# A change to a kernel

A Trainium2 kernel in raw Bass. Each change is traced through the code before it is run; then its result is given, and at the end why.

## The inputs

From the reference program:

~~~python
D_MODEL = 1024
BATCH = 1
SEQ = 128
DEPTH = 2
DEC_BATCH = 1
DEC_SEQ = 2048
PAST_LEN = 256
GRID_W = 64
N_MIXERS = 2
N_ATTN_LAYERS = (DEPTH + 1) // 2
N_MLSTM_LAYERS = DEPTH // 2
HEAD_DIM = 64
N_HEADS = D_MODEL // HEAD_DIM
N_KV_HEADS = N_HEADS // 4
GROUP = N_HEADS // N_KV_HEADS
WINDOW = 128
QBLK = 128
KWIN = QBLK + 2 * WINDOW
ROPE_BASE = 10000.0
ATTN_Q_DIM = N_HEADS * HEAD_DIM
ATTN_KV_DIM = N_KV_HEADS * HEAD_DIM
ATTN_IN_DIM = 2 * ATTN_Q_DIM + 2 * ATTN_KV_DIM
M_HEADS = 8
M_HD = D_MODEL // M_HEADS
M_DIM = M_HEADS * M_HD
M_CHUNK = 64
M_IN_DIM = 5 * M_DIM + 4 * M_HEADS
EPS = 1e-6
kernel_name = 'hybrid_dit_swa_mlstm_step'
_drawn_inputs = setup_inputs
def setup_inputs(seed: int = 0) -> dict:
    key = jax.random.key(seed)
    ks = jax.random.split(key, 24)
    def nrm(k, shape, s):
        return s * jax.random.normal(k, shape, dtype=jnp.float32)
    D = D_MODEL
    i_bias = nrm(ks[19], (N_MLSTM_LAYERS, 2, M_HEADS), 0.1)
    f_bias = 3.0 + nrm(ks[20], (N_MLSTM_LAYERS, 2, M_HEADS), 0.5)
    b_gates = jnp.stack([i_bias[:, 0], f_bias[:, 0], i_bias[:, 1], f_bias[:, 1]], axis=1).reshape(N_MLSTM_LAYERS, 4 * M_HEADS)
    return {
        'x_prompt': nrm(ks[0], (BATCH, SEQ, D), 1.0),
        'x_sample': nrm(ks[1], (DEC_BATCH, DEC_SEQ, D), 1.0),
        'cache_k': nrm(ks[2], (DEC_BATCH, N_ATTN_LAYERS, PAST_LEN, N_KV_HEADS, HEAD_DIM), 1.0),
        'cache_v': nrm(ks[3], (DEC_BATCH, N_ATTN_LAYERS, PAST_LEN, N_KV_HEADS, HEAD_DIM), 1.0),
        'state_C': nrm(ks[4], (DEC_BATCH, N_MLSTM_LAYERS, 2, M_HEADS, M_HD, M_HD), 0.5),
        'state_n': nrm(ks[5], (DEC_BATCH, N_MLSTM_LAYERS, 2, M_HEADS, M_HD), 0.5),
        'state_m': nrm(ks[6], (DEC_BATCH, N_MLSTM_LAYERS, 2, M_HEADS), 0.5),
        'c': nrm(ks[7], (DEC_BATCH, D), 1.0),
        'c_ctx': nrm(ks[8], (D,), 1.0),
        'attn_norm_w': 1.0 + nrm(ks[9], (N_ATTN_LAYERS, D), 0.02),
        'attn_ada_w': nrm(ks[10], (N_ATTN_LAYERS, D, 3 * D), 0.5 * D ** -0.5),
        'attn_ada_b': nrm(ks[11], (N_ATTN_LAYERS, 3 * D), 0.02),
        'attn_w_in': nrm(ks[12], (N_ATTN_LAYERS, D, ATTN_IN_DIM), D ** -0.5),
        'attn_sink': nrm(ks[13], (N_ATTN_LAYERS, N_HEADS), 0.5),
        'attn_w_out': nrm(ks[14], (N_ATTN_LAYERS, ATTN_Q_DIM, D), ATTN_Q_DIM ** -0.5),
        'mlstm_norm_w': 1.0 + nrm(ks[15], (N_MLSTM_LAYERS, D), 0.02),
        'mlstm_ada_w': nrm(ks[16], (N_MLSTM_LAYERS, D, 3 * D), 0.5 * D ** -0.5),
        'mlstm_ada_b': nrm(ks[17], (N_MLSTM_LAYERS, 3 * D), 0.02),
        'mlstm_w_in': nrm(ks[18], (N_MLSTM_LAYERS, D, M_IN_DIM), D ** -0.5),
        'mlstm_b_gates': b_gates,
        'mlstm_w_out': nrm(ks[21], (N_MLSTM_LAYERS, M_DIM, D), M_DIM ** -0.5),
        'final_norm_w': 1.0 + nrm(ks[22], (D,), 0.02),
    }
def setup_inputs(seed=0):
    import zlib
    import numpy as np
    out = dict(_drawn_inputs(seed))
    spreads = {}
    factors = {'state_m': 11.548,
     'attn_norm_w': 2.898,
     'attn_sink': 64.0,
     'final_norm_w': 21.443,
     'cache_k': 8.0,
     'cache_v': 8.0,
     'state_C': 3.294,
     'state_n': 3.922}
    for name, (base, spread) in spreads.items():
        noise = np.random.default_rng([zlib.crc32(name.encode()), seed]).standard_normal(out[name].shape)
        drawn = base * np.exp(spread * noise) if base else spread * noise
        out[name] = __import__('jax').numpy.asarray(drawn.astype(out[name].dtype))
    for name, factor in factors.items():
        out[name] = (out[name] * factor).astype(out[name].dtype)
    return out
~~~

## The kernel

This version passes the check below. Parts that the changes do not touch are left out, as marked.

~~~python
import math
from contextlib import ExitStack
import concourse.bass as bass
from concourse import mybir
F32 = mybir.dt.float32
F32R = mybir.dt.float32r
BF16 = mybir.dt.bfloat16
ALU = mybir.AluOpType
ACT = mybir.ActivationFunctionType
AX = mybir.AxisListType
ds = bass.ds
P = 128
D = 1024
KT = D // P
SAMPLE = 2048
NS = SAMPLE // P
CTX = NS
NT = NS + 1
T = NT * P
PAST = 256
HD = 64
NKV = 4
# ... lines 23 to 52 left out
def at(n):
    return n + 1
class Shelf:
    def __init__(self, nc, base):
        self.nc, self.at = nc, base
# ... lines 58 to 63 left out
def first_stage(E, take, s_first_lo):
    nc = E.nc
    sem = lambda n: E.semaphore(n)
    s_ident, s_vecrows, s_wmask, s_cond, s_bias = (sem(x) for x in (
        "ident_loaded", "vec_rows_loaded", "window_mask_loaded", "cond_loaded", "bias_rows_loaded"))
    s_raw, s_whi = (sem(x) for x in ("first_w_loaded", "first_w_hi"))
# ... lines 70 to 93 left out
    raw, w_hi, w_lo = E.first_w
    vecrows = rows[1][0:48, 0:P]
    junk = E.h_full[:, :, CTX * P:T]
    ckr = xb[3][:, :].rearrange("p (a h r d) -> p a h r d", a=2, h=NKV, r=2)
# ... lines 98 to 101 left out
    x_src = lambda n: E.a["x_prompt"][0] if n == CTX else E.x_tile(n)
    cond_of = lambda n: 1 if n == CTX else 0
# ... lines 104 to 136 left out
    def gpsimd(pool):
# ... lines 138 to 147 left out
        for n in range(NT):
# ... lines 149 to 154 left out
            if n == NT - 5:
                pool.wait_ge(s_raw, 32)
                settle(E, pool)
                pool.tensor_copy(w_hi[:, :, :], raw[:, :, :]).then_inc(s_whi, 1)
# ... lines 159 to 201 left out
    def vector(dve):
# ... lines 203 to 224 left out
        def gate_row(n):
# ... lines 226 to 230 left out
            cols = slice((n % 6 - 4) * 512, (n % 6 - 3) * 512)
# ... lines 232 to 254 left out
        def low_part(n):
            dve.wait_ge(s_hi, n + 1)
            dve.tensor_tensor(E.h_lo[:, :, n * P:(n + 1) * P], htmp[n % 2][:, :, :],
                              E.h_hi[:, :, n * P:(n + 1) * P], ALU.subtract).then_inc(s_lo, 1)
# ... lines 259 to 262 left out
        for h in range(2):
            dve.wait_ge(s_ckt, h + 1)
            v = ckt.rearrange("p (h t) -> p h t", h=NKV)[:, :, h * P:(h + 1) * P]
            ins = dve.tensor_copy(v, E.bank[4 + h][:, :].rearrange("p (h t) -> p h t", h=NKV))
# ... lines 267 to 283 left out
        for n in range(4, 12):
# ... lines 285 to 289 left out
            for t in tiles_with(n):
                tile(t)
                if t == NT - 3:
                    dve.wait_ge(s_whi, 1)
                    dve.tensor_tensor(w_lo[:, :, :], raw[:, :, :], w_hi[:, :, :], ALU.subtract).then_inc(s_first_lo, 2)
# ... lines 295 to 309 left out
    def tensor(pe):
# ... lines 311 to 338 left out
        for t in range(2):
            for h in range(NKV):
# ... lines 341 to 363 left out
    S = Env()
    S.sync, S.gpsimd, S.scalar, S.vector, S.tensor, S.sync_last, S.last_turn = (
        sync, gpsimd, scalar, vector, tensor, sync_last, last_turn)
    S.s_lo, S.s_ha, S.s_hd, S.s_mod, S.s_grow, S.s_gst = s_lo, s_ha, s_hd, s_mod, s_grow, s_gst
    return S
class Projection:
    def __init__(self, E, ctx, tag, blocks_per_iter, buffers=None):
        nc = E.nc
        self.E, self.B = E, blocks_per_iter
        sb = lambda n, s, d=F32: ctx.enter_context(nc.sbuf_tensor(f"{tag}_{n}", s, d))
        sem = lambda n: E.semaphore(f"{tag}_{n}")
        self.raw, self.hi, self.lo = buffers or (
            sb("w_raw", [P, KT, P]), sb("w_hi", [P, KT, P], F32R), sb("w_lo", [P, KT, P], F32R))
# ... lines 377 to 387 left out
    def pool_hi(self, pool, n, loads):
        pool.wait_ge(self.s_raw, at(loads * 16))
        for half in range(2):
            if half == 0:
# ... lines 392 to 395 left out
            k = slice(4 * half, 4 * half + 4)
            pool.tensor_copy(self.hi[:, k, :], self.raw[:, k, :]).then_inc(self.s_hi, 1)
    def act_hi(self, act, n, loads):
        act.wait_ge(self.s_raw, at(loads * 16))
        for half in range(2):
            if half == 0:
# ... lines 402 to 404 left out
            k = slice(4 * half, 4 * half + 4)
            act.copy(self.hi[:, k, :], self.raw[:, k, :]).then_inc(self.s_hi, 1)
    def dve_lo(self, dve, n, halves=(0, 1)):
        for half in halves:
            dve.wait_ge(self.s_hi, at(n * 2 + half + 1))
            k = slice(4 * half, 4 * half + 4)
            dve.tensor_tensor(self.lo[:, k, :], self.raw[:, k, :], self.hi[:, k, :],
                              ALU.subtract).then_inc(self.s_lo, 1)
    def pe_unit(self, pe, n, g, bank):
        self.pe_slices(pe, n, g, bank, 0, KT)
    def pe_slices(self, pe, n, g, bank, k0, k1):
        E = self.E
        t0, t1 = GROUPS[g]
        tok = slice(t0 * P, t1 * P)
# ... lines 419 to 429 left out
def attn_kv_columns(E, kv):
    w_in = E.a["attn_w_in"][0].rearrange("(k p) m -> p k m", p=P)
    return [(0, w_in[:, :, ds(kv * HD + 2 * D, HD)]), (HD, w_in[:, :, ds(kv * HD + (2 * D + NKV * HD), HD)])]
def phase_attn(E):
    nc = E.nc
    SWAP = [(p + 16) % 32 for p in range(32)]
    with ExitStack() as ctx:
        sem = lambda n: E.semaphore(n)
# ... lines 438 to 441 left out
        gT = sb("gT", [P, T])
# ... lines 443 to 445 left out
        spare = E.arena
        q_hi = split("q_hi", E.arena_at + 3 * 4 * D, SAMPLE)
        cs = [spare[:, 3 + b, :].rearrange("p (a n) -> p a n", a=2) for b in range(2)]
        shuf = spare[:, 5, 0:512]
        flat = spare[:, :, :].rearrange("p a n -> p (a n)")
# ... lines 451 to 463 left out
        s_wo = sem("w_out_loaded")
# ... lines 465 to 470 left out
        (s_S, s_nk, s_nm, s_p, s_pT, s_pTA, s_pTB, s_pv, s_sarg, s_es, s_den, s_rd, s_rs, s_gr, s_og, s_ogst) = (
# ... lines 472 to 474 left out
        w_in = E.a["attn_w_in"][0].rearrange("(k p) m -> p k m", p=P)
        s_rq, s_rt, s_rw, s_rb, s_scaled = (sem(x) for x in (
            "recip_turned", "recip_copied", "recip_stored", "recip_rows_loaded", "o_scaled"))
        NU = 2 * NT
# ... lines 479 to 486 stand in the diff
        ROPES = 3 * NG
        NB = 5 * NG
        def unit_bank(m, g):
            return E.bank[(4, 5, 7, 4, 6)[g] if kinds[m] == "g" else (0, 2, 1, 3)[(g + (NG if m == 1 else 0)) % 4]]
        kv_columns = lambda kv: attn_kv_columns(E, kv)
        def width(b):
            return P if b == CTX else 4 * P if b in (0, NS - 1) else 5 * P
        def value_tiles(b):
            if b == CTX:
                return [VT_REQ]
            return [0, 1] + [VT_LAT + b + x for x in (-1, 0, 1) if 0 <= b + x < NS]
        def scores_of(w):
            pair = E.PS[:, 2 * (w % 2):2 * (w % 2) + 2, :].rearrange("p a n -> p (a n)")
            first = 256 if w // 2 < CTX else 512
            return pair[:, first:first + width(w // 2)]
# ... lines 502 to 505 left out
        def keys_part(i):
            if i == NG:
                return slice(0, PAST)
            t0, wl, wc = lat_ctx(i)
            return slice(KLAT + t0, KLAT + t0 + wl)
        queries_part = lambda i: slice(i * 512, i * 512 + 512)
# ... lines 512 to 523 left out
        E.count_from_one = count_from_one
        S = first_stage(E, Shelf(nc, E.attn_where), J.s_lo)
        with nc.Block() as block:
            @block.sync
            def _(sp):
# ... lines 529 to 534 left out
                def rotary(kv, m, g):
# ... lines 536 to 539 left out
                    if g == 0 and m != 1:
                        sp.wait_ge(s_S, at(kv * (2 * NU) + (NU if m == 3 else 0)))
# ... lines 542 to 553 left out
                def store(kv, sub):
                    sp.wait_ge(s_scaled, at((kv * 2 + sub + 1) * QUADS))
                    sp.wait_ge(s_og, at(kv * (2 * NT) + (sub + 1) * NT))
                    done = E.s_kept if (kv, sub) == (NKV - 1, 1) else s_ogst
                    sp.dma_start(E.ogT_dram[kv * 2 + sub], gT[:, :]).then_inc(done, 16)
# ... lines 559 to 561 left out
                for kv in range(NKV):
                    last = kv == NKV - 1
# ... lines 564 to 568 left out
                    sp.wait_ge(s_S, at(kv * (2 * NU)))
# ... lines 570 to 590 left out
                    if last:
                        sp.wait_ge(J.s_unit, at(NKV * 5 * NG))
                        sp.wait_ge(s_rope, at(NKV * ROPES))
                        w_out = E.a["attn_w_out"][0].rearrange("(k p) m -> p k m", p=P)
                        sp.dma_start(spare[:, 0:3, :], w_out[:, 0:3, :]).then_inc(s_wo, 16)
                        sp.wait_ge(s_ogst, at(16 * (KT - 1)))
                        with nc.allow_non_contiguous_dma(reason="512-byte rows"):
                            for n in range(2):
                                sp.dma_start(early_raw[n], E.ogT_dram[0:KT - 1, :, n * P:(n + 1) * P].rearrange("k p t -> p k t")).then_inc(s_ogl, 16)
                        recip_rows(kv, 1)
                        sp.wait_ge(s_S, at(NKV * (2 * NU)))
                        sp.dma_start(spare[:, 3:E.w_ahead, :], w_out[:, 3:E.w_ahead, :]).then_inc(s_wo, 16)
# ... lines 603 to 609 left out
                sp.wait_ge(s_kvst, at(32 * NKV))
                sp.wait_ge(s_wo, at(32))
            @block.gpsimd
            def _(pool):
                S.gpsimd(pool)
                pool.sem_inc(J.s_hi, 2)
                def head(kv, last):
                    rope = 0
                    for m, kind in enumerate(kinds):
                        if kind == "g":
                            sub = m // 2 - 1
                            bbase = kv * (2 * NT) + sub * NT
                            def sink_less_max(b):
                                pool.wait_ge(s_nm, at(kv * (2 * NU) + sub * NU + 2 * b + 2))
# ... lines 624 to 627 left out
                            def scale(r):
                                i = kv * 2 + sub
                                g = gT[:, 4 * r * P:4 * (r + 1) * P]
# ... lines 631 to 638 left out
                            for b in range(NT):
# ... lines 640 to 648 left out
                                if last and m == 4 and b in (9, 13):
                                    n = (b - 9) // 4
                                    pool.wait_ge(s_ogl, at(16 * (n + 1)))
                                    pool.wait_ge(s_scaled, at((2 * NKV - 1) * QUADS + 1))
                                    settle(E, pool)
                                    pool.tensor_copy(early_hi[n][:, 0:KT - 1, :], early_raw[n])
                                    pool.tensor_copy(early_hi[n][:, KT - 1, :], gT[:, n * P:(n + 1) * P]).then_inc(s_ohi, 1)
# ... lines 656 to 671 left out
                for kv in range(NKV):
                    head(kv, kv == NKV - 1)
            @block.scalar
            def _(act):
                S.scalar(act)
                act.wait_ge(s_ready, 1)
                for kv in range(NKV):
                    for g in range(NG):
# ... lines 680 to 685 left out
                        ins = act.copy(kT[HD:P, KLAT + t0:KLAT + t0 + wl], kT[0:HD, KLAT + t0:KLAT + t0 + wl])
                        if wc:
                            act.copy(kT[HD:P, KREQ:KREQ + P], kT[0:HD, KREQ:KREQ + P]).then_inc(s_kdup, 1)
# ... lines 689 to 693 left out
                        act.copy(k_hi[:, keys_part(g)], kT[:, keys_part(g)]).then_inc(s_khi, 1)
                    act.wait_ge(s_pv, at(kv * (2 * NT)))
                    for r, (a, z) in enumerate(VGROUPS):
# ... lines 697 to 699 left out
                        if n_lat:
                            ins = act.copy(vS[:, VT_LAT + a:VT_LAT + a + n_lat, :], src[:, 0:n_lat, :])
                        if z > NS:
                            ins = act.copy(vS[:, VT_REQ:VT_REQ + 1, :], src[:, CTX - a:CTX - a + 1, :])
# ... lines 704 to 706 left out
                    act.copy(kvout[:, 0, :], E.bank[7][:, 0:HD]).then_inc(s_kvo, 1)
                    act.copy(kvout[:, 1, :], E.bank[6][:, 0:HD]).then_inc(s_kvo, 1)
                    act.wait_ge(s_ckl, at(kv * 16 + 16))
                    act.copy(k_hi[:, keys_part(NG)], kT[:, keys_part(NG)]).then_inc(s_khi, 1)
                    for sub in range(2):
                        J.act_hi(act, kv * 5 + 2 + 2 * sub, kv * 6 + 4 + 2 * sub)
                        base = kv * (2 * NU) + sub * NU
# ... lines 714 to 717 left out
                        def turned_second(b):
# ... lines 719 to 723 left out
                            ins = act.copy(probT[b % 2][:, 1, 0:n, :],
                                           E.bank[5][:, 0:n * P].rearrange("p (t q) -> p t q", t=n))
                            if len(value_tiles(b)) == 5:
                                ins = act.copy(probT[b % 2][:, :, 4, :],
                                               E.bank[7][:, 0:2 * P].rearrange("p (h q) -> p h q", h=2))
                            ins.then_inc(s_pTB, 1)
                        def exponential(b, hh):
                            w = 2 * b + hh
                            act.wait_ge(s_nm, at(base + w + 1))
# ... lines 733 to 737 left out
                        for i in range(QPARTS):
                            act.copy(q_hi[:, queries_part(i)], qT[:, queries_part(i)]).then_inc(s_qhi, 1)
                        act.wait_ge(s_pv, at(bbase))
                        for g in range(NG):
                            w = (GROUPS[g][1] - GROUPS[g][0]) * P
                            u = NG * (2 + 2 * sub) + g
                            act.wait_ge(J.s_unit, at(kv * NB + u + 1))
                            act.wait_ge(s_release, at(kv * NB + u - 1))
                            act.activation(gth[g % 2][:, 0:w], unit_bank(2, g)[:, 0:w], ACT.Tanh, scale=0.5).then_inc(s_gth, 1)
                            if g >= NG - 3 and g < NG - 1:
# ... lines 748 to 765 stand in the diff
                gate_row = S.vector(dve)
                dve.wait_ge(s_ready, 1)
                gate_row(11)
                dve.wait_ge(s_const, at(16))
# ... lines 770 to 786 left out
                def head(kv, last):
                    rope = 0
                    dve.wait_ge(s_nm, at(kv * (2 * NU)))
                    dve.tensor_scalar(nsk, sink[:, kv * 4:kv * 4 + 4].rearrange("p (a b) -> p a b", a=2), -1.0, None, ALU.mult).then_inc(s_nk, 1)
                    for m, kind in enumerate(kinds):
                        sub = m // 2 - 1
                        base = kv * (2 * NU) + sub * NU
                        bbase = kv * (2 * NT) + sub * NT
                        def softmax_max(w):
                            b, hh = w // 2, w % 2
                            n = width(b)
                            dve.wait_ge(s_S, at(base + w + 1))
# ... lines 799 to 805 left out
                            dve.tensor_tensor_reduce(x, y, window(b),
                                                     scale=-(HD ** -0.5), scalar=nsk[:, sub, hh:hh + 1],
                                                     op0=ALU.add, op1=ALU.min,
                                                     accum_out=negm[:, b % 2, hh:hh + 1]).then_inc(s_nm, 1)
# ... lines 810 to 817 left out
                        def denominators(b):
# ... lines 819 to 826 left out
                            if b == CTX:
                                dve.wait_ge(s_rq, at((kv * 2 + sub) * QUADS + 1))
                            dve.reciprocal(rden[:, b // 4 % 4, :, b % 4], den[:, p, :]).then_inc(s_rd, 1)
                        def gate(b):
                            g = gT[:, b * P:(b + 1) * P]
# ... lines 832 to 842 left out
                        def keys_low(i):
                            c = keys_part(i)
                            dve.wait_ge(s_khi, at(kv * (NG + 1) + i + 1))
                            dve.tensor_tensor(k_lo[:, c], kT[:, c], k_hi[:, c], ALU.subtract).then_inc(s_klo, 1)
                        def queries_low(i):
                            c = queries_part(i)
                            dve.wait_ge(s_qhi, at((kv * 2 + sub) * QPARTS + i + 1))
                            dve.tensor_tensor(q_lo[:, c], qT[:, c], q_hi[:, c], ALU.subtract).then_inc(s_qlo, 1)
                        for g in range(NG):
                            t0, t1 = GROUPS[g]
                            w = (t1 - t0) * P
                            tok = slice(t0 * P, t1 * P)
                            if g == NG - 1 and kind != "g":
                                J.dve_lo(dve, kv * 5 + m + 1)
                            if kind == "kv":
                                if g == 0:
                                    dve.wait_ge(s_S, at(kv * (2 * NU)))
# ... lines 860 to 862 left out
                                dve.tensor_copy(gT[HD:P, tok], unit_bank(m, g)[HD:P, 0:w]).then_inc(s_release, 1)
# ... lines 864 to 867 left out
                            elif kind == "q":
                                if g == 0 and m == 3:
                                    dve.wait_ge(s_S, at(kv * (2 * NU) + NU))
                                ins = rope_unit(kv, rope, m, P, qT, 0, CTX * P, g)
# ... lines 872 to 879 left out
                            else:
# ... lines 881 to 894 left out
                                dve.scalar_tensor_tensor(gT[:, tok], gth[g % 2][:, 0:w], 1.0, unit_bank(m, g)[:, 0:w],
# ... lines 896 to 898 left out
                        for s in range(1, NT + 2):
# ... lines 900 to 902 left out
                            if s < NT + 1:
                                turned_first(s - 1)
                                denominators(s - 1)
                            if s >= 2:
# ... lines 907 to 921 stand in the diff
            def _(pe):
                def unit(kv, m, g, k0=0, k1=KT):
                    sub = m // 2 - 1
                    if k0 > 0:
                        pass
                    elif kinds[m] == "g":
                        if g == 0 and sub == 0:
                            pe.wait_ge(s_vS, at(kv * 3 + 3))
                        elif g == 0:
                            pe.wait_ge(s_pTA, at(kv * (2 * NT) + NT))
                            pe.wait_ge(s_pTB, at(kv * (2 * NT) + NT))
                        elif g == 2 and sub == 0:
                            pe.wait_ge(s_kvo, at(kv * 2 + 2))
                        elif g == 3:
                            pe.wait_ge(s_release, at(kv * NB + NG * m + 1))
                        elif g == 4 and sub == 1:
                            pe.wait_ge(s_og, at(kv * (2 * NT) + NT))
                    elif m != 1 and g < 4:
                        pe.wait_ge(s_nm, at(kv * (2 * NU) + (NU if m == 3 else 0) - (2 if g < 2 and (kv or m) else 0)))
                    else:
                        pe.wait_ge(s_release, at(kv * NB + NG * m + g - 3))
                    J.pe_slices(pe, kv * 5 + m, g, unit_bank(m, g), k0, k1)
                def values_turned(kv):
# ... lines 945 to 952 left out
                    for r, (a, z) in enumerate(VGROUPS):
                        for t in range(a, z):
                            ins = pe.transpose(E.bank[4 + r][:, (t - a) * HD:(t - a + 1) * HD],
                                               gT[HD:P, t * P:(t + 1) * P], E.ident[HD:P, HD:P])
# ... lines 957 to 960 left out
                def attend(kv, sub, after):
                    m = 2 + 2 * sub
                    base = kv * (2 * NU) + sub * NU
                    bbase = kv * (2 * NT) + sub * NT
                    def scores(b):
                        if b >= 1:
                            pe.wait_ge(s_nm, at(base + 2 * b))
                        rows = [slice(HD * hh, HD * hh + HD) for hh in range(2)]
                        q = [qT[r, b * P:(b + 1) * P] for r in rows]
                        if b == CTX:
                            for hh, r in enumerate(rows):
                                pe.matmul(E.bank[2 * hh + 1][:, 0:P], q[hh], kT[r, KREQ:KREQ + P],
                                          start=True, stop=True).then_inc(s_S, 1)
                            return
                        k0, k1 = KLAT + max(b - 1, 0) * P, KLAT + min(b + 2, NS) * P
                        t = slice(b * P, (b + 1) * P)
# ... lines 977 to 980 left out
                        for n, (x, y) in enumerate(parts):
                            for hh, r in enumerate(rows):
                                ins = pe.matmul(E.bank[2 * hh + 1][:, 0:k1 - k0], x[r, t], y[r, k0:k1],
                                                start=(n == 0), stop=(n == 2))
                                if n == 2:
                                    ins.then_inc(s_S, 1)
# ... lines 987 to 1012 left out
                    for g in range(3):
                        unit(kv, m, g)
# ... lines 1015 to 1020 left out
                    unit(kv, m, 3)
                    scores(1)
                    unit(kv, m, 4)
                    pe.wait_ge(s_release, at(kv * NB + NG * m + 4))
                    turn(0)
                    for s in range(2, NT + 2):
                        if s < NT:
                            scores(s)
                        if s == NT and after:
                            unit(*after, 0, 0, KT // 2)
# ... lines 1031 to 1042 stand in the diff
                    pe.wait_ge(S.s_lo, GROUPS[g][1])
                    if g == 0:
                        pe.wait_ge(S.s_mod, 2)
                    elif g == 1:
                        pe.wait_ge(S.s_grow, 3)
# ... lines 1048 to 1050 left out
                    unit(0, 0, g)
                for kv in range(NKV):
                    if kv:
                        for g in range(1, NG):
                            unit(kv, 0, g)
                    for g in range(NG):
                        unit(kv, 1, g)
                        if g == 1:
                            values_turned(kv)
                        if g == 3:
                            keys_turned(kv)
                    attend(kv, 0, (kv, 3))
# ... lines 1063 to 1068 stand in the diff
    w_lo = E.w_low
    w_hi = E.w_hi
    xb = [take(f"xb{j}_out0", [P, D]) for j in (1, 0)][::-1]
    raw = E.arena
# ... lines 1073 to 1084 left out
    s_w, s_whi, s_wlo, s_g, s_oghi, s_oglo, s_y, s_t, s_x1 = (sem(x) for x in (
        "w_loaded", "w_hi_ready", "w_lo_ready", "gate_loaded", "og_hi_ready", "og_lo_ready",
        "y_done", "y_gated", "residual_added"))
    s_sq, s_std, s_rs, s_xn, s_tp, s_ha, s_hd, s_hi, s_lo = (sem(x) for x in (
        "sum_of_squares", "root_mean_square", "rms_reciprocal", "normalised", "transposed",
        "modulated_act", "modulated_dve", "hi_part", "lo_part"))
# ... lines 1091 to 1097 stand in the diff
    hbank = [E.bank[4:6], E.bank[6:8]]
    halves = lambda t: t[:, :].rearrange("p (a n) -> p a n", a=2)
    cond_of = lambda n: 1 if n == CTX else 0
    w_out = E.a["attn_w_out"][0].rearrange("(k p) m -> p k m", p=P)
    m_in = E.a["mlstm_w_in"][0].rearrange("(k p) m -> p k m", p=P)
    def sync(sp):
# ... lines 1104 to 1108 left out
        def load_x(n):
# ... lines 1110 to 1112 left out
            sp.dma_start(xb[n % 2][:, :], E.a["x_prompt"][0] if n == CTX else E.x_tile(n)).then_inc(s_x[n % 2], 16)
        sp.dma_start(gw_raw.rearrange("p (k m) -> p k m", k=KT), m_in[:, :, 5 * D:5 * D + 4 * MH]).then_inc(s_gw, 16)
        sp.dma_start(raw[:, E.w_ahead:KT, :], w_out[:, E.w_ahead:KT, :]).then_inc(s_w, 16)
# ... lines 1116 to 1156 left out
    def scalar(act):
# ... lines 1158 to 1164 left out
        def biased(g):
            t0, t1 = GROUPS[g]
            act.wait_ge(s_unit, g + 1)
            act.wait_ge(s_gbias, 16)
# ... lines 1169 to 1177 stand in the diff
            if n >= 2:
                if n == 2:
                    modulate(0)
                modulate(n - 1)
# ... lines 1182 to 1193 left out
    def vector(dve):
        def og_low(n):
            dve.wait_ge(s_oghi, n + 1 - EARLY_OG)
            dve.tensor_tensor(og_lo[n % 3], og_raw[n % 3], og_hi[n % 3], ALU.subtract).then_inc(s_oglo, 1)
# ... lines 1198 to 1202 left out
                                         E.hshift[:, 1, cond_of(n), k:k + 1], ALU.mult, ALU.add)
            last.then_inc(s_hd, 1)
        def low(n):
            dve.wait_ge(s_hi, n + 1)
# ... lines 1207 to 1214 stand in the diff
        dve.wait_ge(s_gwlo, 1)
        og_low(2)
        for n in range(NT):
            j = n % 2
            dve.wait_ge(s_y, n + 1)
            dve.wait_ge(s_g, 32 if n == CTX else 16)
# ... lines 1221 to 1236 left out
        low(NT - 1)
        dve.wait_ge(s_y, NT)
    def tensor(pe):
        def product(n, half, k):
# ... lines 1241 to 1251 stand in the diff
                    for half in range(2):
                        ins = product(n, half, k)
                    if k == KT - 1:
                        ins.then_inc(s_y, 1)
        def products(n):
            pe.wait_ge(s_oglo, n + 1 - EARLY_OG)
            pe.wait_ge(s_t, n - 1)
            for half in range(2):
                for k in range(KT):
                    ins = product(n, half, k)
# ... lines 1262 to 1277 left out
        def gate_unit(g):
            t0, t1 = GROUPS[g]
            tok = slice(t0 * P, t1 * P)
# ... lines 1281 to 1290 left out
            for k in range(KT):
                w = slice(k * 4 * MH, (k + 1) * 4 * MH)
# ... lines 1293 to 1312 left out
class GateTiles:
    def __init__(self, E, nat, shelf):
        self.E = E
        tile = lambda name, shape: shelf(f"gt_{name}", shape)
        sem = lambda n: E.semaphore(f"gt_{n}")
# ... lines 1318 to 1323 left out
        self.entry, self.last, self.nlast = (tile(n, [P, 8]) for n in ("entry", "last", "nlast"))
# ... lines 1325 to 1352 left out
    def act_context(self, act):
        act.wait_ge(self.s_cM, 1)
        act.activation(self.MWc[:, 2:4, :], self.MWc[:, 0:2, :], ACT.Exp, scale=-1.0).then_inc(self.s_ctx, 1)
        for d in range(2):
            cols = slice(d * P, (d + 1) * P)
# ... lines 1358 to 1360 left out
    def act_weights(self, act):
        act.wait_ge(self.s_last, 2)
        for d in range(2):
            cols = slice(d * P, (d + 1) * P)
# ... lines 1365 to 1373 left out
    def dve(self, dve, s_consts, s_m0, J):
        E = self.E
# ... lines 1376 to 1383 left out
        ends = slice(P - 1, P + 1)
        sets = ((P, self.G, self.lf, self.b, self.U, self.R), (MH, self.Gc, self.lfc, self.bc, self.Uc, self.Rc))
        for n, (rows, G, lf, b, U, R) in enumerate(sets):
            dve.wait_ge(self.s_ln, n + 1)
            step(dve.scalar_tensor_tensor(pair(lf), part(G, 1), 0.0, pair(lf), ALU.min, ALU.subtract))
# ... lines 1389 to 1394 left out
        for rows, G, lf, b, U, R in sets:
            dve.tensor_tensor(pair(U), part(G, 0), pair(b), ALU.subtract).then_inc(self.s_U, 1)
# ... lines 1397 to 1404 left out
        dve.tensor_tensor(self.m_out[:, :], self.bc[:, ends], self.nlastc[:, 0:2], ALU.subtract).then_inc(self.s_mout, 1)
# ... lines 1406 to 1423 left out
        dve.tensor_tensor(heads(self.dec_row), self.O[:, :, 1:NS + 1], heads(self.last_row), ALU.subtract).then_inc(self.s_dd, 1)
# ... lines 1425 to 1450 left out
        E = self.E
# ... lines 1452 to 1463 left out
        E = self.E
# ... lines 1465 to 1477 left out
        E = self.E
# ... lines 1479 to 1488 left out
class FinalOutput:
    def __init__(self, E):
        self.E = E
        sem = lambda n: E.semaphore(f"{n}_out1")
# ... lines 1493 to 1495 left out
        self.w_hi = [h[:, :, 512:1024] for h, full in parts]
        slot = lambda h, k: h[:, k, 1024:2048]
        tile3 = lambda h, k: slot(h, k).rearrange("p (k t) -> p k t", t=P)
        self.og_lo = [tile3(E.h_lo, j) for j in range(3)]
# ... lines 1500 to 1507 left out
        self.s_w = [sem(f"w_loaded{half}") for half in range(2)]
        (self.s_rows, self.s_whi, self.s_wlo, self.s_oghi, self.s_oglo, self.s_y, self.s_t, self.s_x1, self.s_sq,
# ... lines 1510 to 1519 left out
        with self.E.nc.allow_non_contiguous_dma(reason="512-byte rows"):
            sp.dma_start(self.og_raw[n % 3][:, k0:k1, :], self.E.ogT_dram[k0:k1, :, n * P:(n + 1) * P].rearrange("k p t -> p k t")).then_inc(self.s_og[n % 3], 16)
    def sp_weights(self, sp):
        w_out = self.E.a["mlstm_w_out"][0].rearrange("(k p) m -> p k m", p=P)
        for half in range(2):
            sp.dma_start(self.w_raw[half], w_out[:, :, half * 512:half * 512 + 512]).then_inc(self.s_w[half], 16)
    def sp_early(self, sp):
        E = self.E
# ... lines 1528 to 1556 left out
    def act_first_og(self, act, i, gT):
        hi, raw = self.og_hi[0], self.og_raw[0]
        if i < 2:
            act.wait_ge(self.s_og[0], 16)
            k = slice(0, 4) if i == 0 else slice(4, KT - 1)
            act.copy(hi[:, k, :], raw[:, k, :]).then_inc(self.s_first_hi, 1)
        else:
            act.copy(hi[:, KT - 1, :], gT[:, 0:P]).then_inc(self.s_first_hi, 1)
    def dve_first_og(self, dve, gT):
        hi, lo = self.og_hi[0], self.og_lo[0]
        dve.wait_ge(self.s_first_hi, 3)
        dve.tensor_tensor(lo[:, 0:KT - 1, :], self.og_raw[0][:, 0:KT - 1, :], hi[:, 0:KT - 1, :], ALU.subtract)
        dve.tensor_tensor(lo[:, KT - 1, :], gT[:, 0:P], hi[:, KT - 1, :], ALU.subtract).then_inc(self.s_oglo, 1)
    def act(self, act):
        E = self.E
        for half in range(2):
            act.wait_ge(self.s_w[half], 16)
        for k in range(KT):
            for half in range(2):
                act.copy(self.w_hi[half][:, k, :], self.w_raw[half][:, k, :]).then_inc(self.s_whi, 1)
        for n in range(NT):
# ... lines 1578 to 1587 left out
            act.dma_start(E.out_prompt if n == CTX else E.out_sample[n * P:(n + 1) * P, :], self.y[j]).then_inc(self.s_st[j], 16)
    def dve(self, dve):
        E = self.E
        halves = lambda t: t.rearrange("p (a n) -> p a n", a=2)
        def og_low(n):
            dve.wait_ge(self.s_oghi, n)
            dve.tensor_tensor(self.og_lo[n % 3], self.og_raw[n % 3], self.og_hi[n % 3],
                              ALU.subtract).then_inc(self.s_oglo, 1)
        for k in range(KT):
            for half in range(2):
                dve.wait_ge(self.s_whi, 2 * k + half + 1)
                dve.tensor_tensor(self.w_lo[half][:, k, :], self.w_raw[half][:, k, :], self.w_hi[half][:, k, :],
                                  ALU.subtract).then_inc(self.s_wlo, 1)
# ... lines 1601 to 1603 left out
        for n in range(NT):
# ... lines 1605 to 1608 left out
            dve.tensor_tensor(halves(self.scaled[j]), E.PS[:, 2 * j:2 * j + 2, :], halves(self.gate[1 if n == CTX else 0]),
# ... lines 1610 to 1622 left out
    def pe(self, pe):
        E = self.E
        LAG = 2
        lo, hi = self.og_lo[0], self.og_hi[0]
        pe.wait_ge(self.s_first_hi, 3)
        for i in range(KT + LAG):
            for half in range(2):
                if i < KT:
                    pe.wait_ge(self.s_whi, 2 * i + half + 1)
                    pe.matmul(E.bank[half][:, :], hi[:, i, :], self.w_hi[half][:, i, :], start=(i == 0), stop=False)
# ... lines 1633 to 1635 left out
            for half in range(2):
                if k >= 0:
                    pe.wait_ge(self.s_wlo, 2 * k + half + 1)
                    pe.matmul(E.bank[half][:, :], lo[:, k, :], self.w_hi[half][:, k, :], start=False, stop=False)
                    ins = pe.matmul(E.bank[half][:, :], hi[:, k, :], self.w_lo[half][:, k, :], start=False, stop=(k == KT - 1))
        ins.then_inc(self.s_y, 1)
        for n in range(1, NT):
# ... lines 1643 to 1646 left out
            for half in range(2):
                out = E.bank[2 * j + half][:, :]
                for k in range(KT):
                    w_hi, w_lo = self.w_hi[half][:, k, :], self.w_lo[half][:, k, :]
# ... lines 1651 to 1654 left out
def phase_mlstm(E):
# ... lines 1656 to 1658 left out
    with ExitStack() as ctx:
        fixed = Shelf(nc, E.where)
        sb = lambda n, s, d=F32: fixed(f"m_{n}", s, d)
        sem = lambda n: E.semaphore(f"m_{n}")
        E.causal = sb("causal", [P, 2, P])
        E.cols = sb("gate_columns", [P, MH, NT, 3, 2])
        E.decay = sb("decay_factors", [P, 2, MH, NS])
# ... lines 1666 to 1672 left out
        qT, gT = sb("qT", [P, T]), sb("gT", [P, T])
# ... lines 1674 to 1690 left out
        (s_E, s_qw, s_W, s_S, s_P, s_num, s_den, s_rec, s_part, s_hm, s_hT, s_og, s_ogst) = (sem(x) for x in (
# ... lines 1692 to 1697 left out
        NU = 5 * NG
# ... lines 1699 to 1711 left out
        E.count_from_one = count_from_one
# ... lines 1713 to 1716 left out
        EARLY = 12
        with nc.Block() as block:
            @block.sync
            def _(sp):
# ... lines 1721 to 1750 left out
                def head(h, last):
# ... lines 1752 to 1765 left out
                    for c in range(NT):
                        x = c % NB
                        if last and c == NB:
                            sp.wait_ge(J.s_unit, at(MH * NU - 4))
                            F.sp_weights(sp)
                            sp.wait_ge(J.s_unit, at(MH * NU))
# ... lines 1772 to 1783 left out
                    first = EARLY * P if last else 0
                    if last:
                        sp.wait_ge(s_og, at(h * NT + EARLY))
                        sp.dma_start(E.ogT_dram[h, :, 0:first], gT[:, 0:first]).then_inc(s_oga, 16)
# ... lines 1788 to 1792 left out
                    sp.dma_start(E.ogT_dram[ds(h, 1), :, first:T].rearrange("a p t -> (a p) t"), gT[:, first:T]).then_inc(s_ogst, 16)
# ... lines 1794 to 1800 left out
            def _(pool):
# ... lines 1802 to 1835 left out
                pool.wait_ge(J.s_unit, at(MH * NU))
                F.pool(pool)
            @block.scalar
            def _(act):
                def value_columns(h, g, bank, done):
# ... lines 1841 to 1844 left out
                    act.copy(vt[g % 2][:, 0:w], bank[:, 0:w]).then_inc(s_vev, 1)
                def value_tiles(h, g, bank):
                    t0, t1 = GROUPS[g]
                    act.wait_ge(s_vT, at(h * NG + g + 1))
                    act.copy(v1[:, t0:t1, 0:MHD], bank[:, 0:(t1 - t0) * P].rearrange("p (c e) -> p c e", e=P)).then_inc(s_v1, 1)
# ... lines 1850 to 1866 left out
                def head(h, last):
                    def evac(u):
                        m, g = u // NG, u % NG
                        tok, w = span(g)
                        act.wait_ge(J.s_unit, at(h * NU + NG + u + 1))
# ... lines 1872 to 1874 left out
                        elif kinds[m] == "q":
                            act.copy(qT[:, tok], src).then_inc(s_relA, 1)
                        elif kinds[m] == "o":
                            act.activation(gT[:, tok], src, ACT.Tanh, scale=0.5).then_inc(s_relA, 1)
# ... lines 1879 to 1887 left out
                    act.wait_ge(s_S, at(h * NT))
# ... lines 1889 to 1894 left out
                    for i in range(NA):
# ... lines 1896 to 1903 left out
                        for c in (2 * i - 2, 2 * i - 1):
                            if 0 <= c < NT:
# ... lines 1906 to 1912 left out
                                act.copy(dst, E.bank[6 + c % 2][:, 0:2 * E1].rearrange("p (d e) -> p d e", d=2)).then_inc(s_kvb, 1)
# ... lines 1914 to 1937 left out
                act.wait_ge(J.s_unit, at(MH * NU))
                F.act(act)
            @block.vector
            def _(dve):
# ... lines 1942 to 1947 left out
                def head(h, last):
# ... lines 1949 to 1983 left out
                    for s in range(STEPS):
                        if s < NT:
                            dve.wait_ge(s_S, at(h * NT + s + 1))
# ... lines 1987 to 2023 left out
            def _(pe):
# ... lines 2025 to 2043 left out
                def head(h, last):
                    def unit(u):
                        if u == 0:
                            pe.wait_ge(s_P, at(h * NT))
                        elif u == 2:
                            pe.wait_ge(s_hm, at(h * NT))
                        elif u == 3 and h == 0:
                            pe.wait_ge(L.s_done, 5)
                        elif 4 <= u < 4 + NA:
                            pe.wait_ge(s_relA, at(h * NA + u - 3))
                        elif u >= 4:
                            pe.wait_ge(s_relD, at(h * NG + u - 3 - NA))
                        J.pe_unit(pe, h * 5 + 1 + u // NG, u % NG, E.bank[u % 4])
# ... lines 2057 to 2105 left out
                    for s in range(STEPS):
                        if s < NT:
# ... lines 2108 to 2114 left out
                            pe.matmul(E.bank[s % 2][:, 0:P], kT[:, tok], qT[:, tok], start=True, stop=True).then_inc(s_S, 1)
# ... lines 2116 to 2148 left out
def build(nc, a, outs):
    E = Env()
    E.nc, E.a = nc, a
    (E.out_prompt, E.out_sample, new_k, new_v, E.new_C, E.new_n, E.new_m) = outs
    E.out_prompt = E.out_prompt[0]
    E.out_sample = E.out_sample[0]
    E.new_k = new_k[0, 0].rearrange("s h d -> s (h d)")
    E.new_v = new_v[0, 0].rearrange("s h d -> s (h d)")
    E.cache_v = a["cache_v"][0, 0].rearrange("(t p) h d -> p t (h d)", p=P)
    E.x_tile = lambda n: a["x_sample"][0, ds(n * P, P), :] if not isinstance(n, int) else a["x_sample"][0, n * P:(n + 1) * P, :]
    dram = lambda n, s: nc.dram_tensor(n, s, F32, kind="Internal").ap()
    E.gates_dram = dram("gate_rows", [2, 2, D])
    E.ckt_dram = dram("cached_keys_turned", [P, NKV * PAST])
    E.recip_dram = dram("reciprocals_by_token", [2 * NKV, 3, 2, 4 * P])
    E.ogT_dram = dram("gated_output", [KT, P, T])
    E.x1_dram = dram("layer0_output", [T, D])
    E.gate_dram = dram("gates_by_token", [4 * MH, SAMPLE])
    E.gate_ctx_dram = dram("gates_by_token_ctx", [4 * MH, P])
    E.rows_lat = dram("gate_rows_mlstm", [MH * NS, 4, P])
    E.rows_ctx = dram("gate_rows_mlstm_ctx", [MH, 4, P])
    with ExitStack() as ctx:
        sb = lambda n, s, d=F32: ctx.enter_context(nc.sbuf_tensor(n, s, d))
        E.s_tick = ctx.enter_context(nc.semaphore("tick"))
        E.s_kept = ctx.enter_context(nc.semaphore("last_attention_output_stored"))
# ... lines 2173 to 2176 left out
        E.semaphore = semaphore
        E.from_one = lambda: list(phase_semaphores)
# ... lines 2179 to 2182 left out
        E.start_at_one = start_at_one
# ... lines 2184 to 2189 left out
        E.PS = ctx.enter_context(nc.psum_tensor("psum", [P, 8, 512], F32))
        E.bank = [E.PS[:, b, :] for b in range(8)]
        E.ident = sb("ident", [P, P])
        E.eps = sb("eps", [P, 1])
        E.one = sb("one", [P, 1])
        E.hscale = sb("hscale", [P, 2, 2, KT])
        E.hshift = sb("hshift", [P, 2, 2, KT])
        with ExitStack() as c1:
# ... lines 2198 to 2203 left out
            with ExitStack() as cw:
                where = nc.sbuf_base
                E.w_low, E.w_ahead = cw.enter_context(nc.sbuf_tensor("w_low", [P, KT, D], F32R)), 5
# ... lines 2207 to 2253 left out
~~~

## The check

Each version is built for the chip and then run in the instruction-level simulator with its race detector on. The run must end, and the outputs must be finite and agree with the reference within bounds. A version can fail by a data race, a semaphore race, a deadlock, NaN or inf, wrong values, a read of memory that it has not written, or a refusal by the build. The simulator fills memory that was never written with NaN and refuses most reads of bytes that still belong to an earlier tile.

## Change 1, to the kernel above

~~~diff
--- before.py
+++ after.py
@@ -479,8 +479,9 @@
         E.og_tile = lambda t, j: t[:, :, (NT - 1 - j) * P:(NT - j) * P]
         early_raw = [E.og_tile(E.h_full, n)[:, 0:KT - 1, :] for n in range(2)]
         early_hi, early_lo = ([E.og_tile(t, n) for n in range(2)] for t in (E.h_hi, E.h_lo))
-        s_ogl, s_ohi, s_ewhi = (sem(x) for x in ("early_og_loaded", "early_og_hi", "early_w_hi"))
-        EARLY_W = 3
+        s_ogl, s_ohi, s_ewhi, s_eogl, s_ewlo = (sem(x) for x in (
+            "early_og_loaded", "early_og_hi", "early_w_hi", "early_og_lo", "early_w_lo"))
+        E.w_order = (1, 2, 0, 3, 4, 5, 6, 7)
         QUADS = 3
         LONE = 4 * QUADS
         kinds = ["kv", "q", "g", "q", "g"]
@@ -748,18 +749,24 @@
                                 exponential(g - NG + 3, 0)
                                 exponential(g - NG + 3, 1)
                                 sink_exp(g - NG + 3)
+                        last = kv == NKV - 1 and sub == 1
                         for s in range(1, NT + 1):
+                            if last and s == CTX:
+                                act.wait_ge(s_wo, at(16))
+                                act.wait_ge(s_S, at(NKV * (2 * NU) - 2))
+                                act.copy(E.w_hi[:, 1, :], spare[:, 1, :]).then_inc(s_ewhi, 1)
                             if 2 <= s < NT:
                                 exponential(s, 0)
                             turned_second(s - 1)
                             if 2 <= s < NT:
                                 exponential(s, 1)
                                 sink_exp(s)
-                        if kv == NKV - 1 and sub == 1:
-                            act.wait_ge(s_wo, at(16))
+                        if last:
                             act.wait_ge(s_S, at(NKV * (2 * NU)))
                             act.wait_ge(s_nm, at(NKV * (2 * NU)))
-                            for k in range(EARLY_W):
+                            for k in E.w_order[1:E.w_ahead]:
+                                if k == 3:
+                                    act.wait_ge(s_wo, at(32))
                                 act.copy(E.w_hi[:, k, :], spare[:, k, :]).then_inc(s_ewhi, 1)
             @block.vector
             def _(dve):
@@ -907,15 +914,20 @@
                                 gate(s - 2)
                             if s in (6, 8) and not (last and m == 4):
                                 J.dve_lo(dve, kv * 5 + m + 1, (s // 2 - 3,))
-                            if s in (11, 15) and last and m == 4:
-                                n = (s - 11) // 4
+                            if s in (11, NT - 1) and last and m == 4:
+                                n = s // CTX
                                 dve.wait_ge(s_ohi, at(n + 1))
                                 dve.tensor_tensor(early_lo[n][:, 0:KT - 1, :], early_raw[n], early_hi[n][:, 0:KT - 1, :], ALU.subtract)
-                                dve.tensor_tensor(early_lo[n][:, KT - 1, :], gT[:, n * P:(n + 1) * P], early_hi[n][:, KT - 1, :], ALU.subtract)
+                                dve.tensor_tensor(early_lo[n][:, KT - 1, :], gT[:, n * P:(n + 1) * P], early_hi[n][:, KT - 1, :], ALU.subtract).then_inc(s_eogl, 1)
+                            if s >= NT and last and m == 4:
+                                k, c = E.w_order[0], slice((s - NT) * 512, (s - NT) * 512 + 512)
+                                dve.wait_ge(s_ewhi, at(1))
+                                dve.tensor_tensor(E.w_low[:, k, c], spare[:, k, c], E.w_hi[:, k, c], ALU.subtract).then_inc(s_ewlo, 1)
                         if last and m == 4:
-                            for k in range(EARLY_W - 1):
-                                dve.wait_ge(s_ewhi, at(k + 1))
-                                dve.tensor_tensor(E.w_low[:, k, :], spare[:, k, :], E.w_hi[:, k, :], ALU.subtract)
+                            for i in range(1, 3):
+                                k = E.w_order[i]
+                                dve.wait_ge(s_ewhi, at(i + 1))
+                                dve.tensor_tensor(E.w_low[:, k, :], spare[:, k, :], E.w_hi[:, k, :], ALU.subtract).then_inc(s_ewlo, 1)
                 for kv in range(NKV):
                     head(kv, kv == NKV - 1)
             @block.tensor
@@ -1031,12 +1043,27 @@
                         if s < NT + 1:
                             turn(s - 1)
                         if s == NT and after:
-                            unit(*after, 0, KT // 2, KT)
+                            unit(*after, 0, KT // 2, KT - 2)
+                        if s == NT + 1 and after:
+                            unit(*after, 0, KT - 2, KT)
+                        if s == NT and (kv, sub) == (NKV - 1, 1):
+                            pe.wait_ge(s_nm, at(NKV * (2 * NU)))
+                            pe.wait_ge(s_ohi, at(2))
+                            pe.wait_ge(s_ewhi, at(1))
+                            first_tiles(E.w_order[0], early_hi, E.w_hi, True)
+                        if s == NT + 1 and (kv, sub) == (NKV - 1, 1):
+                            pe.wait_ge(s_eogl, at(2))
+                            first_tiles(E.w_order[0], early_lo, E.w_hi)
                         if s == 2:
                             pe.wait_ge(s_release, at(kv * NB + NG * m + 5))
                             if sub == 0:
                                 pe.wait_ge(s_cvl, at(kv * 16 + 16))
                         pv(s - 2)
+                def first_tiles(k, og, w, start=False):
+                    for n in range(2):
+                        for half in range(2):
+                            pe.matmul(E.bank[2 * n + half][:, :], og[n][:, k, :], w[:, k, half * 512:half * 512 + 512],
+                                      start=start, stop=False)
                 S.tensor(pe)
                 pe.wait_ge(s_ready, 1)
                 for g in range(NG):
@@ -1063,6 +1090,14 @@
                     for g in range(1, NG):
                         unit(kv, 3, g)
                     attend(kv, 1, (kv + 1, 0) if kv + 1 < NKV else None)
+                first, second = E.w_order[0:2]
+                pe.wait_ge(s_ewhi, at(2))
+                first_tiles(second, early_hi, E.w_hi)
+                first_tiles(second, early_lo, E.w_hi)
+                pe.wait_ge(s_ewlo, at(2))
+                first_tiles(first, early_hi, E.w_low)
+                pe.wait_ge(s_ewlo, at(3))
+                first_tiles(second, early_hi, E.w_low)
 def first_output(E, L, take):
     nc = E.nc
     sem = lambda n: E.semaphore(f"{n}_out0")
@@ -1091,7 +1126,7 @@
     s_og = [sem(f"og_loaded{j}") for j in range(3)]
     s_x = [sem(f"x_loaded{j}") for j in range(2)]
     s_st = [sem(f"stored{j}") for j in range(2)]
-    EARLY_OG, EARLY_W = 2, 2
+    EARLY_OG, EARLY_W = 2, 3
     og_hi, og_lo, og_raw = ([E.og_tile(t, j) for j in range(3)] for t in (E.h_hi, E.h_lo, E.h_full))
     modulated = lambda n, k0, k1: E.h_full[:, k0:k1, n * P:(n + 1) * P]
     ybank = [E.PS[:, 0:2, :], E.PS[:, 2:4, :]]
@@ -1169,9 +1204,8 @@
             act.activation(L.nat[:, t0 * P:t1 * P], E.bank[GATE_BANK[g]][0:4 * MH, 0:(t1 - t0) * P], ACT.Identity,
                            bias=gbias[:, 0:1]).then_inc(s_nat, 1)
         act.wait_ge(E.s_kept, 16)
-        for k in range(EARLY_W + 1, KT):
-            if k == E.w_ahead:
-                act.wait_ge(s_w, 16)
+        act.wait_ge(s_w, 16)
+        for k in range(E.w_ahead, KT):
             act.copy(w_hi[:, k, :], raw[:, k, :]).then_inc(s_whi, 1)
         for n in range(NT):
             j = n % 2
@@ -1207,8 +1241,8 @@
             dve.tensor_tensor(E.h_lo[:, :, n * P:(n + 1) * P], modulated(n, 0, KT),
                               E.h_hi[:, :, n * P:(n + 1) * P], ALU.subtract).then_inc(s_lo, 1)
         for k in range(EARLY_W, KT):
-            if k > EARLY_W:
-                dve.wait_ge(s_whi, k - EARLY_W)
+            if k >= E.w_ahead:
+                dve.wait_ge(s_whi, k - E.w_ahead + 1)
             dve.tensor_tensor(w_lo[:, k, :], raw[:, k, :], w_hi[:, k, :], ALU.subtract).then_inc(s_wlo, 1)
         dve.wait_ge(s_gwhi, 1)
         dve.tensor_tensor(gw_lo[:, 0:GW], gw_raw, gw_hi[:, 0:GW], ALU.subtract).then_inc(s_gwlo, 1)
@@ -1241,11 +1275,11 @@
             j = n % 3
             out = E.bank[2 * (n % 2) + half][:, :]
             c = slice(half * 512, half * 512 + 512)
-            pe.matmul(out, og_lo[j][:, k, :], w_hi[:, k, c], start=(k == 0), stop=False)
+            pe.matmul(out, og_lo[j][:, k, :], w_hi[:, k, c], start=(k == 0 and n >= EARLY_OG), stop=False)
             pe.matmul(out, og_hi[j][:, k, :], w_lo[:, k, c], start=False, stop=False)
             return pe.matmul(out, og_hi[j][:, k, :], w_hi[:, k, c], start=False, stop=(k == KT - 1))
         def first_products():
-            for k in range(KT):
+            for k in E.w_order[2:]:
                 if k >= EARLY_W:
                     pe.wait_ge(s_wlo, k - EARLY_W + 1)
                 for n in range(EARLY_OG):
~~~

### Trace

1. Hunks in order.
 - Setup: adds semaphores `s_eogl` and `s_ewlo`; `E.w_order = (1, 2, 0, 3, ...)` replaces `EARLY_W = 3`.
 - ACT: `w_hi[:, 1]` is copied before step s = 16 of the last sub-head. Slots 2, 0, 3, 4 follow the loop.
 - DVE: the second `early_lo` moves from s = 15 to s = 16 and both now increment `s_eogl`. `w_low[:, 1]` is written in halves at s = 17 and 18, then slots 2 and 0.
 - PE: the `after` unit is split at slice 6. `first_tiles` accumulates w slots 1 and 2 into banks 0 to 3.
 - `first_output`: `EARLY_W` becomes 3, ACT copies slots 5 to 7, DVE's waits shift, `start` is dropped for n < 2, and `first_products` walks slots 0, 3..7.

2. Early ACT copy. Lines: `act.wait_ge(s_wo, at(16))`, `act.wait_ge(s_S, at(NKV * (2 * NU) - 2))`. NU = 34, so the total is 272 and the wait is for 270. The last two increments are block 16 (CTX), both from the `b == CTX` branch. So all latent scores through b = 15 are complete, while CTX may still read `qT` and `kT`. At ACT s = 16, `exponential(15, 1)` has already waited for the maxima of every latent window. Does slot 1 of `w_hi` share bytes with `qT` or `kT`? The lines that place `w_hi` are left out. The latent path alone reads split parts such as `k_hi`, `k_lo`, `q_hi`, `q_lo`, which fits a choice of slot 1 first; the printed lines show no overlap.

3. Can ACT stall there for ever? The first w load follows `J.s_unit` at its full count, reached by `unit(kv, m, 4)` before PE's main loop, and the rope count. It needs nothing of ACT s ≥ 16 in the printed lines. PE issues `scores(15)` at its s = 15, ahead of `turn(14)`. No cycle.

4. PE at s = 17 runs `turn(16)`, then waits for all `s_nm`, `s_ohi` 2 and `s_ewhi` 1. DVE's last maximum needs CTX scores, issued at PE s = 16. `s_ohi` 2 comes from Pool at b = 13, which needs `s_ogl` 32 and the first scaled quad, both earlier work. `s_ewhi` 1 comes from step 2. ACT's `turned_second(15)` needs `turn(15)`, issued at PE s = 16. None of these waits for `pv(15)`, which stands behind the new waits.

5. PE at s = 18 waits `s_eogl` 2. DVE runs n = 11 // 16 = 0 at s = 11 and n = 16 // 16 = 1 at s = 16. DVE s = 16 waits for Pool b = 13 and calls `gate(14)`; `pv(14)` is issued at PE s = 16, before the new waits. The wait is reachable. The increment sits on the second subtract, while slot 1 was written by the first; VectorE's queue is strict FIFO in the Trainium skill's PSUM page, though that page speaks of the queue. The warning in the VectorE page, that a same-engine reader can see stale tails, concerns a reader with no semaphore; here PE waits on a later instruction's completion, as `dve_first_og` also signals only on its second write.

6. Banks 0 to 3 at s = 17. Scores live in `E.PS[:, 2 * (w % 2):...]`, so these banks hold them. DVE reads them until `s_nm`; PE waits for the full count. Might ACT's `exponential` read the same banks after the maximum? For the next head, `unit` with g = 2, 3 writes banks 1 and 3 after only the full `s_nm`, so the exponent's argument is not in PSUM. Turned probabilities are in banks 5 and 7 by `turned_second`; the other turn and `pv` bank lines are left out, but units 0 and 1 of the next head already use banks 0 to 3 in this window. No bank collision follows from the printed lines.

7. Accumulation. The first `first_tiles` call has `start=True` once per bank for `bank[2 * n + half]`, each matmul covering 512 columns, the whole bank. The skill's PSUM page has `first_mm` clear exactly that bank and quadrants, so the four groups are independent. Terms for slot 1: hi·hi, lo·hi, hi·lo. Slot 2: hi·hi, lo·hi, hi·lo. `first_products` adds three terms for 0, 3, 4, 5, 6, 7. All eight slots occur once. `start=(k == 0 and n >= EARLY_OG)` is false for n = 0, 1, so slot 0 does not clear. For n ≥ 2 the `products` loop still begins at k = 0 and starts its banks.

8. Counts. `s_ewhi`: slot 1 → 1, slot 2 → 2, slot 0 → 3, slots 3 and 4 → 5. DVE at i = 1 waits 2 for k = 2, at i = 2 waits 3 for k = 0. `s_ewlo`: the halves of slot 1 → 2, slot 2 → 3, slot 0 → 4. PE waits 2 before using slot 1's low part and 3 before slot 2's. All agree.

9. ACT slots 3 and 4. Raw bytes: `act.wait_ge(s_wo, at(32))` stands before k = 3, and both loads are then complete. Formerly these slots were copied after `act.wait_ge(E.s_kept, 16)`, the last store from `gT`. Is that wait lost for bytes that still hold `gT`? Slots 3 and 4 now wait only for all scores and maxima. Whether they overlap `gT`, `vS` or `probT` is decided by left-out placement lines; nothing printed puts them there. The old bound of three also matches the first load, `spare[:, 0:3, :]`. This remains the least visible place.

10. `first_output`. ACT waits `s_w` 16, then slots 5, 6, 7 give `s_whi` 1, 2, 3. DVE: k = 3, 4 need no wait, since both operands were finished in the earlier block, as slot 2's were before; k = 5 waits 1, k = 7 waits 3. `s_wlo` runs 1 to 5 for k = 3 to 7; PE waits `k - 3 + 1`. Slot 0's `w_low` was written before the block's end. `E.s_kept` is still waited before slot 5.

11. The split unit: slices 0..4, 4..6, 6..8. `unit` skips its waits for k0 > 0. The body of `pe_slices` is partly left out, so its handling of k0 = 6 is not visible; no printed line contradicts it. The next head's other units still come after s = 18, and `J.s_unit` is needed by others only later.

12. Names and operands: `first_tiles` is defined before `attend` is called; its operands are the same F32R tiles that `product` uses. `w_low` halves of 512 at s = 17, 18 stay within 1024. Two more semaphores are small growth.

13. Weighing: no certain fault. The riskiest accesses are the writes to `w_hi` slots 1, 3 and 4 over former attention tiles, guarded by the `s_S` and `s_nm` waits; the early use of banks 0 to 3 is closed by `pe.wait_ge(s_nm, at(NKV * (2 * NU)))`. A pass is expected; if it fails, a data race over those slots is the likeliest.

Verdict before the run: it passes the check (chance of passing: 75 in 100).

### Result

The version failed with a data race.

~~~text
RaceCondition: Single-core race (core 0)
WRITE(w_out_hi_55) without proper synchronization with prior op READ(gT_58) which is DVE instruction #1580, but this WRITE is only synchronized with DVE instructions through #1574.
Prior Instruction I-8243 : DVE TensorTensor out=[dt.float32r@h_lo_set+17152:[[17408, 128], [1, 128]]] in=[dt.float32@gT_58_set+128:[[2176, 128], [1, 128]], dt.float32r@h_hi_set+17152:[[17408, 128], [1, 128]]] op=AluOpType.subtract  update:S[early_og_lo]++1
Current Instruction I-4083 : ACT TensorCopy wait:S[w_out_loaded]>=33 out=[dt.float32r@w_out_hi_55_set+3072:[[8192, 128], [1, 1024]]] in=[dt.float32@arena_51_set+3072:[[8192, 128], [1, 1024]]]  update:S[early_w_hi]++1
~~~

## Trying a fix

Offset 3072 of `w_out_hi_55` is slot 3 of `w_hi`, written by ACT after `s_wo` reached `at(32)`, 33. The prior reader, DVE #1580, is the second `early_lo` subtract for n = 1, reading `gT` from column 128. ACT is synchronized with DVE only through #1574; nothing orders it after that read. Step 9 raised this overlap and dismissed it. The change's `for k in E.w_order[1:E.w_ahead]:` pulled slots 3 and 4 ahead of `E.s_kept`, so Pool's scaling and the last store of `gT` are exposed too. If `gT` starts inside slot 3, its 2176 columns also cover slot 4. A repair must order both slots after the subtract and the store. Waiting before k = 3 does that and leaves slots 1, 2 and 0 early.

~~~diff
--- before.py
+++ after.py
@@ -768,4 +768,6 @@
                                 if k == 3:
                                     act.wait_ge(s_wo, at(32))
+                                    act.wait_ge(s_eogl, at(2))
+                                    act.wait_ge(E.s_kept, 16)
                                 act.copy(E.w_hi[:, k, :], spare[:, k, :]).then_inc(s_ewhi, 1)
             @block.vector
~~~

`s_eogl` at 2 covers the reported read; `E.s_kept` at 16 covers the last store, which itself waits for every gate and scaling. Its count has no `at`, as in the later wait. In the printed lines PE needs only `s_ewhi` 2 and DVE only 3, both given before k = 3, so no cycle appears. The store's call is left out, and it likely stands in this block. Remaining risk: the split unit, or another overlap that this race hid. Chance of passing: 84 in 100.

The patched version passed the check.

The pass confirms that the two added waits together remove the reported race and bring no deadlock; no run tested either alone, and the patched version was not run on a chip. This cures the fault. The store waits for the full `s_og` count, and `gate(15)` and `gate(16)` follow the subtract on DVE, so `E.s_kept` likely covers the subtract and the `s_eogl` wait likely adds nothing; the lines of `gate` that would show its increment of `s_og` are left out. Slots 3 and 4 stay in the attention block but lose their overlap with the last gates and the `gT` store. The printed code shows no other place to mend.

## Why change 1 failed

The deciding rule comes from the message and the code: a write must be ordered after every earlier read of the same bytes. Before the change `act.wait_ge(E.s_kept, 16)` in `first_output`, after the attention block, stood ahead of slot 3 and all later slots. The Trainium skill's overview calls unsynchronised engines on shared memory a real hazard, so a chip could be harmed too: the subtract, or a `gT` store not yet finished, could read weights.

The trace in hindsight. Step 9 reached the place and let it go. It asked whether the wait on `E.s_kept` was lost for bytes still holding `gT`, then answered "nothing printed puts them there" and explained the old bound by the first load of three slots.

The printed code spoke against that. `E.s_kept` is incremented only by the DMA that reads `gT[:, :]` for the last sub-head, and the old loop placed that wait directly before its first write, `w_hi[:, 3, :]`, although the raw bytes of slots 3 and 4 were already loaded. A wait for the end of a `gT` read ahead of a `w_hi` write points to shared bytes. The next question was which uses of `gT` may follow the last `s_nm`: the moved `early_lo` subtract, `gate(15)`, `gate(16)`, the store, likely `gate(14)` (the first lines of DVE's step are left out), and any work of Pool on `gT` still pending.

Step 5 rested partly on FIFO issue and on `dve_first_og`, neither of which states completion order; its conclusion agrees with the run, since the patched version keeps those lines and passed. Step 6 overstated its evidence: of the next head's units only g = 0, in bank 0, is issued in that window, and the rest come after `attend`; the run raised nothing against its conclusion. Step 13 named slots 1, 3 and 4 as the likeliest place of a race, yet called them guarded by the `s_S` and `s_nm` waits, which do not cover the subtract, and forecast a pass.

To carry over. When a copy is hoisted above a wait on another buffer's store, treat that wait as a sign of shared bytes, and list every read and write of that buffer that the remaining waits do not order before the copy.
